# A change to a kernel

A Trainium2 kernel in raw Bass. Each change is traced through the code before it is run; then its result is given, and at the end why.

## The inputs

From the reference program:

~~~python
D_MODEL = 1024
BATCH = 1
SEQ = 1024
DEPTH = 1
DEC_BATCH = 1
DEC_SEQ = 32
PAST_LEN = 512
CHUNK = 64
D_MIX = D_MODEL
CONV_W = D_MIX // 2
CONV_GROUPS = 8
CONV_GROUP_DIM = CONV_W // CONV_GROUPS
CONV_K = 3
M_HEADS = 4
M_DV = (D_MIX - CONV_W) // M_HEADS
M_DK = M_DV // 2
D_FF = ((8 * D_MODEL // 3 + 127) // 128) * 128
N_IN = 3 * CONV_W + 2 * M_HEADS * M_DK + 2 * M_HEADS * M_DV + 2 * M_HEADS
EPS = 1e-6
kernel_name = 'hybrid_conv_mlstm_macaron_stream_step'
_drawn_inputs = setup_inputs
def setup_inputs(seed: int = 0) -> dict:
    key = jax.random.key(seed)
    ks = jax.random.split(key, 32)
    nrm = lambda k, shape, s: jax.random.normal(k, shape, jnp.float32) * s
    gain = lambda k, shape: 1.0 + 0.05 * jax.random.normal(k, shape, jnp.float32)
    b_f = jnp.linspace(3.0, 6.0, M_HEADS, dtype=jnp.float32)[None, :] + nrm(ks[13], (DEPTH, M_HEADS), 0.1)
    return {
        'x_prompt': nrm(ks[0], (BATCH, SEQ, D_MODEL), 1.0),
        'x_sample': nrm(ks[1], (DEC_BATCH, DEC_SEQ, D_MODEL), 1.0),
        'cache_conv': nrm(ks[2], (DEPTH, DEC_BATCH, CONV_K - 1, CONV_W), 1.0),
        'state_C': nrm(ks[3], (DEPTH, DEC_BATCH, M_HEADS, M_DK, M_DV), 0.1),
        'state_n': jnp.abs(nrm(ks[4], (DEPTH, DEC_BATCH, M_HEADS, M_DK), 0.5)),
        'state_m': nrm(ks[5], (DEPTH, DEC_BATCH, M_HEADS), 0.5),
        'ffn1_norm': gain(ks[6], (DEPTH, D_MODEL)),
        'ffn1_w_gate': nrm(ks[7], (DEPTH, D_MODEL, D_FF), D_MODEL ** -0.5),
        'ffn1_w_up': nrm(ks[8], (DEPTH, D_MODEL, D_FF), D_MODEL ** -0.5),
        'ffn1_w_down': nrm(ks[9], (DEPTH, D_FF, D_MODEL), D_FF ** -0.5),
        'mix_norm': gain(ks[10], (DEPTH, D_MODEL)),
        'w_in': nrm(ks[11], (DEPTH, D_MODEL, N_IN), D_MODEL ** -0.5),
        'b_igate': nrm(ks[12], (DEPTH, M_HEADS), 0.1),
        'b_fgate': b_f,
        'conv_w': nrm(ks[14], (DEPTH, CONV_K, CONV_W), 0.5),
        'conv_b': nrm(ks[15], (DEPTH, CONV_W), 0.01),
        'g_conv': gain(ks[16], (DEPTH, CONV_GROUPS, CONV_GROUP_DIM)),
        'g_mlstm': gain(ks[17], (DEPTH, M_HEADS, M_DV)),
        'w_out': nrm(ks[18], (DEPTH, D_MIX, D_MODEL), D_MIX ** -0.5),
        'ffn2_norm': gain(ks[19], (DEPTH, D_MODEL)),
        'ffn2_w_gate': nrm(ks[20], (DEPTH, D_MODEL, D_FF), D_MODEL ** -0.5),
        'ffn2_w_up': nrm(ks[21], (DEPTH, D_MODEL, D_FF), D_MODEL ** -0.5),
        'ffn2_w_down': nrm(ks[22], (DEPTH, D_FF, D_MODEL), D_FF ** -0.5),
        'final_norm': gain(ks[23], (D_MODEL,)),
    }
def setup_inputs(seed=0):
    import zlib
    import numpy as np
    out = dict(_drawn_inputs(seed))
    spreads = {}
    factors = {'state_C': 3.776, 'state_m': 3.798, 'conv_b': 7.932, 'g_mlstm': 3.979, 'ffn2_norm': 3.574}
    for name, (base, spread) in spreads.items():
        noise = np.random.default_rng([zlib.crc32(name.encode()), seed]).standard_normal(out[name].shape)
        drawn = base * np.exp(spread * noise) if base else spread * noise
        out[name] = __import__('jax').numpy.asarray(drawn.astype(out[name].dtype))
    for name, factor in factors.items():
        out[name] = (out[name] * factor).astype(out[name].dtype)
    return out
~~~

## The kernel

This version passes the check below. Parts that the changes do not touch are left out, as marked.

~~~python
import numpy as np
import concourse.bass as bass
from concourse import mybir
from contextlib import ExitStack
FP32 = mybir.dt.float32
FP32R = mybir.dt.float32r
BF16 = mybir.dt.bfloat16
ALU = mybir.AluOpType
ACT = mybir.ActivationFunctionType
D_MODEL = 1024
SEQ = 1024
DEC_SEQ = 32
TOKENS = SEQ + DEC_SEQ
P = 128
KT = D_MODEL // P
D_FF = ((8 * D_MODEL // 3 + 127) // 128) * 128
FT = D_FF // P
BLOCKS = 3
BLK = TOKENS // BLOCKS
# ... lines 20 to 24 left out
DK = DV // 2
# ... lines 26 to 35 left out
def block_columns(b):
    return slice(b * BLK, (b + 1) * BLK)
# ... lines 38 to 48 left out
    sh.squared = sh.sem("squared")
    sh.square_added = sh.sem("square_added")
    sh.stats_done = sh.sem("stats_done")
    sh.root_step = sh.sem("root_step")
    sh.root_ready = sh.sem("root_ready")
    sh.roots_spread = sh.sem("roots_spread")
    sh.scaled = sh.sem("scaled")
    sh.norm_high = sh.sem("norm_high")
    sh.norm_low = sh.sem("norm_low")
# ... lines 58 to 73 left out
def norm_squares(act, sh, n, ready, before):
    for k in range(KT):
        act.wait_ge(ready, before + k + 1)
# ... lines 77 to 99 left out
    for i, at in enumerate(PIECE_AT):
        last = pe.matmul(bank[:, i:i + 1], sh.norm.square_sum[:, at:at + P],
                         sh.mean_all[:, 0:1], start=True, stop=True)
    last.then_inc(sh.stats_done, 1)
def norm_spread(pe, sh, n, bank):
    pe.wait_ge(sh.root_ready, n + 1)
    for i, at in enumerate(PIECE_AT):
        new = max(0, i * P - at)
        last = pe.matmul(bank[:, at + new:at + P], sh.norm.roots[:, i:i + 1].to_broadcast([P, P]),
# ... lines 109 to 112 left out
    if n:
        dve.wait_ge(sh.root_ready, n)
    dve.tensor_scalar(sh.norm.means, bank[:, 0:PIECES], EPS, None, ALU.add).then_inc(sh.root_step, 1)
def norm_roots_dve(dve, sh, n, bank):
    dve.wait_ge(sh.roots_spread, n + 1)
    if n:
# ... lines 119 to 125 stand in the diff
                          stored(sh.in_hi[:, i % KT, block_columns(n % BLOCKS)].bitcast(FP32)), ALU.subtract
                          ).then_inc(sh.norm_low, 1)
    for k in range(KT):
        i = n * KT + k
        if also is not None:
            also(k)
        if i >= 3:
            dve.wait_ge(sh.norm_low, i - 2)
        dve.scalar_tensor_tensor(sh.norm.normed[:, i % 3, :], sh.x[:, k, block_columns(n % BLOCKS)],
                                 sh.vectors[:, gain + k:gain + k + 1], sh.norm.inv_rms[:, :],
# ... lines 136 to 141 stand in the diff
        i = n * KT + k
        if also is not None:
            also(k)
        act.wait_ge(sh.scaled, i + 1)
        act.activation(stored(sh.in_hi[:, k, block_columns(n % BLOCKS)]), by_parity(sh.norm.normed[:, i % 3, :]), ACT.Copy
                       ).then_inc(sh.norm_high, 1)
def products(pe, out, w_hi, w_lo, in_hi, in_lo, first=True, last=True, low_ready=None, resumed=False):
    in_hi, in_lo = streamed(in_hi), streamed(in_lo)
    if resumed:
        pe.matmul(out, w_hi, in_hi, start=False, stop=False, skip_group_check=True)
        pe.matmul(out, w_hi, in_lo, start=False, stop=False, skip_group_check=True)
        return pe.matmul(out, w_lo, in_hi, start=False, stop=last, skip_group_check=True)
    pe.matmul(out, w_hi, in_hi, start=first, stop=False)
    if low_ready is not None:
        pe.matmul(out, w_lo, in_hi, start=False, stop=False)
        pe.wait_ge(*low_ready)
        return pe.matmul(out, w_hi, in_lo, start=False, stop=last)
    pe.matmul(out, w_hi, in_lo, start=False, stop=False)
    return pe.matmul(out, w_lo, in_hi, start=False, stop=last)
KINDS = ("gate", "up", "down")
SLOT = {("gate", 0): 0, ("up", 0): 1, ("gate", 1): 2, ("up", 1): 3, ("down", 0): 4, ("down", 1): 5}
FIRST_TILES = (("gate", 0), ("up", 0), ("gate", 1), ("up", 1), ("down", 0), ("down", 1))
def wide_buffers(sh, sb, over=lambda n, shape, dt: None, weights_first=False):
    sh.eighth_tokens = over("eighth_tokens", [P, D_MODEL], FP32)
    def more(a, kind):
        tiles = sb(f"{kind}_more", [P, 3, D_MODEL], FP32 if kind == "raw" else FP32R)
# ... lines 168 to 179 left out
    sh.w_loaded = {w: [sh.sem(f"ffn_{w}_loaded{j}") for j in range(2)] for w in KINDS}
    sh.ffn_w_high = {w: sh.sem(f"ffn_{w}_high") for w in KINDS}
    sh.ffn_w_low = {w: sh.sem(f"ffn_{w}_low") for w in KINDS}
def ffn_weights(sh, base, w_gate, w_up, w_down):
    f = Shared()
    f.base = base
    f.view = {"gate": w_gate.rearrange("(k p) n -> p k n", p=P), "up": w_up.rearrange("(k p) n -> p k n", p=P),
              "down": w_down.rearrange("(f p) n -> p f n", p=P)}
    f.loaded, f.high, f.low = sh.w_loaded, sh.ffn_w_high, sh.ffn_w_low
    return f
def weight_load(sp, sh, f, w, tile, j, slots=SLOT):
# ... lines 191 to 197 left out
def weight_high(act, sh, f, w, j, pair, slots=SLOT):
    act.wait_ge(f.loaded[w][j], pair * 16 + (f.base * 16 + 16))
    act.activation(sh.w_hi[SLOT[w, j]], sh.raw[slots[w, j]], ACT.Copy).then_inc(f.high[w], 1)
def weight_low(dve, sh, f, w, j, pair, slots=SLOT):
    dve.wait_ge(f.high[w], pair * 2 + (f.base * 2 + j + 1))
    dve.tensor_tensor(sh.w_lo[SLOT[w, j]], sh.raw[slots[w, j]], sh.w_hi[SLOT[w, j]].bitcast(FP32),
                      ALU.subtract).then_inc(f.low[w], 1)
def hidden_buffers(nc, name, ctx):
    return [ctx.enter_context(nc.sbuf_tensor(f"{name}_{n}", [P, 2, BLK], dt))
# ... lines 207 to 209 left out
def ffn_phase(nc, sh, name, f, own_norm, gain, out_norm, out_gain, following=None, hidden_tensors=None, head=None, tail=None):
    with ExitStack() as ctx:
        silu, hidden, h_hi, h_lo = hidden_tensors or hidden_buffers(nc, name, ctx)
        gate_bank, up_bank, down_bank = sh.bank[0:2], sh.bank[2:4], sh.bank[4:8]
        s = Shared()
        s.gate_done = sh.sem(f"{name}_gate_done")
        s.up_done = sh.sem(f"{name}_up_done")
# ... lines 217 to 220 left out
        s.down_done = sh.sem(f"{name}_down_done")
        s.x_added = sh.sem(f"{name}_x_added")
        sh.x_added = s.x_added
        block = sh.block
        PAIRS_F = FT // 2
# ... lines 226 to 232 left out
        def _(sp):
# ... lines 234 to 242 left out
        def _(pool):
# ... lines 244 to 251 left out
        def _(act):
# ... lines 253 to 308 left out
        def _(dve):
# ... lines 310 to 328 left out
            def body(pair, first, last):
                for b in range(BLOCKS):
# ... lines 331 to 358 left out
                    if last and b:
                        add_down(r, b, range(4))
                        norm_roots_dve(dve, sh, out_norm + b - 1, gate_bank[0])
                        def between(k):
                            add_down(r, b, LAST_ADDS[b].get(k, ()))
                            if b == 2 and k == 5:
                                following.late_low(dve)
# ... lines 366 to 374 left out
        def _(pe):
# ... lines 376 to 404 left out
            def down(pair, r, b, first, last):
# ... lines 406 to 449 left out
PLAIN = 2
PRODUCTS = ("x11", "s2", "s1", "s3", "x12", "x22", "s4")
DOWN_RAW = {**SLOT, ("down", 0): SLOT["gate", 0], ("down", 1): SLOT["gate", 1]}
TILE_OF = {0: (1, 1), 1: (0, 0), 2: (0, 1), 3: (1, 0)}
def last_ffn_phase(nc, sh, f, own_norm, gain, tail):
    PAIRS_F = FT // 2
    HALF = KT // 2
    block = sh.block
    bank = sh.bank
    hidden, h_hi, h_lo = sh.four
    silu_four = sh.silu_four
    base = f.base
    s = Shared()
    s.gate_done = sh.sem("ffn2_gate_done")
    s.up_done = sh.sem("ffn2_up_done")
# ... lines 465 to 468 left out
    s.down_done = sh.sem("ffn2_down_done")
    s.x_added = sh.sem("ffn2_x_added")
    sh.x_added = s.x_added
    q = Shared()
    q.product_done = sh.sem("seven_product_done")
    q.first_copied = sh.sem("seven_first_copied")
    q.summed = sh.sem("seven_summed")
    q.t_made = sh.sem("weight_sum_made")
    q.t_high = sh.sem("weight_sum_high")
    q.t_low = sh.sem("weight_sum_low")
    q.s_step = sh.sem("input_sum_step")
    q.s_high = sh.sem("input_sum_high")
    gate_bank, up_bank, down_bank = bank[0:2], bank[2:4], bank[4:8]
    seven_banks = {"gate": (bank[2], bank[0], bank[1]), "up": (bank[3], bank[4], bank[5])}
    seven_down = (bank[6], bank[7], bank[0], bank[1])
    last_silu = hidden[:, 2:4, :]
    inputs = {"x11": [(sh.in_hi[:, k, block_columns(0)], sh.in_lo[:, k, block_columns(0)]) for k in range(HALF)],
# ... lines 486 to 491 left out
    def w_halves(w, j, half):
        cols = slice(half * 512, (half + 1) * 512)
        return sh.w_hi[SLOT[w, j]][:, cols], sh.w_lo[SLOT[w, j]][:, cols]
    def t_halves(i):
        t = sh.t_halves[(0, 1, 2, 1)[i]]
        return t[:, 0, :], t[:, 1, :]
    def weights_of(w, name):
        return {"x11": lambda: w_halves(w, 0, 0), "x12": lambda: w_halves(w, 0, 1), "s4": lambda: w_halves(w, 1, 1),
                "s1": lambda: t_halves(0), "s2": lambda: t_halves(1), "s3": lambda: t_halves(2),
                "x22": lambda: t_halves(3)}[name]()
    done_at = {name: i + 1 for i, name in enumerate(PRODUCTS)}
# ... lines 503 to 511 stand in the diff
    def _(sp):
        def load(w, tile_pair, slots):
            for j in range(2):
                weight_load(sp, sh, f, w, tile_pair * 2 + j, j, slots)
        def pair_loads(pair, number, seven, next_tile, last):
            if not (isinstance(number, int) and number == 0):
                sp.wait_ge(f.low["gate"], number * 2 + (base * 2 + 2))
                if seven:
                    sp.wait_ge(q.t_made, kind_index(pair, "gate") * 4 + 4)
                load("down", pair, DOWN_RAW)
            if last:
                return
            if not (isinstance(number, int) and number == 0):
                sp.wait_ge(f.low["down"], number * 2 + (base * 2 + 2))
            else:
                sp.wait_ge(f.low["gate"], base * 2 + 2)
            load("gate", next_tile, SLOT)
            sp.wait_ge(f.low["up"], number * 2 + (base * 2 + 2))
            if seven:
                sp.wait_ge(q.t_made, kind_index(pair, "up") * 4 + 4)
            load("up", next_tile, SLOT)
        for pair in range(PLAIN):
# ... lines 534 to 543 left out
    def _(pool):
# ... lines 545 to 549 left out
    def _(act):
        def t_high(w, i, kind, first=False):
            work, hi, _ = t_parts(i)
            act.wait_ge(q.t_made, kind * 4 + T_MADE[i])
            if i == 3:
                act.wait_ge(q.product_done, kind * 7 + done_at["s2"])
            elif not first:
                act.wait_ge(q.product_done, kind * 7 + (done_at[{0: "s1", 1: "x22", 2: "s3"}[i]] - 7))
            act.activation(hi, work, ACT.Copy).then_inc(q.t_high, 1)
        def hidden_act(step, j, silu, middle=None):
# ... lines 560 to 562 left out
            if middle is not None:
                middle()
            act.wait_ge(s.hidden_ready, step[1] + (j + 1))
            if not (isinstance(step[1], int) and step[1] == 0):
                act.wait_ge(s.down_done, step[2])
            act.activation(stored(h_hi[:, j, :]), by_parity(hidden[:, j, :]), ACT.Copy).then_inc(s.hidden_high, 1)
        def highs(w, number, before):
# ... lines 570 to 584 stand in the diff
                step = (r * 2, r * 2, r * 8)
# ... lines 586 to 613 stand in the diff
            def first_copy(w, kind, into):
                act.wait_ge(q.product_done, kind * 7 + 1)
                if w == "gate":
                    act.wait_ge(s.hidden_ready, tiles)
                else:
                    act.wait_ge(s.hidden_low, tiles)
                act.activation(into[:, 2, :], seven_banks[w][0][:, 0:BLK], ACT.Copy).then_inc(q.first_copied, 1)
            def silu(i):
                if i == 1:
                    act.wait_ge(q.product_done, kg * 7 + done_at["x12"])
                    act.activation(silu_four[:, 1, :], seven_banks["gate"][0][:, 0:BLK], ACT.Silu
                                   ).then_inc(s.silu_ready, 1)
                else:
                    act.wait_ge(q.summed, kg * 5 + {0: 3, 2: 4, 3: 5}[i])
                    act.activation(silu_four[:, i, :], silu_four[:, i, :], ACT.Silu).then_inc(s.silu_ready, 1)
            def high(i):
# ... lines 630 to 662 stand in the diff
        def alone(pair, tiles, last):
            number = pair + PAIRS_F
            step = (pair * 2 + PLAIN * 4, number * 2 + PAIRS_F * 2, pair * 8 + PAIRS_F * 16)
            highs("down", number, (s.down_done, step[2]))
            def next_highs():
                if not last:
                    act.wait_ge(s.up_done, step[0] + 1)
                    weight_high(act, sh, f, "gate", 0, number + 1)
                    weight_high(act, sh, f, "up", 0, number + 1)
# ... lines 672 to 679 left out
            if not last:
                act.wait_ge(s.up_done, step[0] + 2)
# ... lines 682 to 689 left out
    def _(dve):
        def t_make(w, i, kind):
            w11, w21 = (sh.raw[SLOT[w, 0]][:, h * 512:(h + 1) * 512] for h in range(2))
            w12, w22 = (sh.raw[SLOT[w, 1]][:, h * 512:(h + 1) * 512] for h in range(2))
            work = t_parts(i)[0]
            a, c = {0: (w12, w11), 1: (w22, work), 2: (w22, w12), 3: (w21, work)}[i]
            if i == 2:
                dve.wait_ge(q.t_low, kind * 4 + (T_SPLIT[2] - 4)) if not (isinstance(kind, int) and kind == 0) else None
            elif not (isinstance(kind, int) and kind == 0 and i == 0):
                dve.wait_ge(q.t_low, kind * 4 + {0: 0, 1: T_SPLIT[0], 3: T_SPLIT[1]}[i])
            dve.tensor_tensor(work, a, c, ALU.subtract).then_inc(q.t_made, 1)
        def t_low(i, kind):
            work, hi, lo = t_parts(i)
            dve.wait_ge(q.t_high, kind * 4 + T_SPLIT[i])
            dve.tensor_tensor(lo, work, hi.bitcast(FP32), ALU.subtract).then_inc(q.t_low, 1)
        def hidden_of(step, j, silu):
            dve.wait_ge(s.silu_ready, step[1] + (j + 1))
            dve.wait_ge(s.up_done, step[0] + (j + 1))
# ... lines 708 to 712 left out
            dve.tensor_tensor(stored(h_lo[:, j, :]), by_parity(hidden[:, j, :]), stored(h_hi[:, j, :].bitcast(FP32)),
                              ALU.subtract).then_inc(s.hidden_low, 1)
        def add(count, b, d, banks):
            dve.wait_ge(s.down_done, count + (d + 1))
            dve.scalar_tensor_tensor(sh.x[:, d, block_columns(b)], banks[d % 4][:, 0:BLK], 0.5,
                                     sh.x[:, d, block_columns(b)], ALU.mult, ALU.add).then_inc(s.x_added, 1)
        def own_adds_done(count):
            if not (isinstance(count, int) and count <= 0):
                dve.wait_ge(s.x_added, count)
        steps = [0]
        def step_op(out, a, c, op):
            if steps[0]:
                dve.wait_ge(q.s_step, steps[0])
            dve.tensor_tensor(out, a, c, op).then_inc(q.s_step, 1)
            steps[0] += 1
        def whole(out, name_or_pair):
            hi, lo = name_or_pair
            step_op(out, hi.bitcast(FP32), lo.bitcast(FP32), ALU.add)
        def s_low(name, k, temp, n):
# ... lines 732 to 778 stand in the diff
                if b:
# ... lines 780 to 805 stand in the diff
                dve.wait_ge(q.product_done, kind * 7 + product)
                dve.tensor_tensor(out, bank_part[:, 0:BLK], other, ALU.add).then_inc(q.summed, 1)
            def a16(w, kind, into):
                dve.wait_ge(q.first_copied, kind + 1)
                if w == "gate":
# ... lines 811 to 813 left out
                sum_op(kind, 1, into[:, 3, :], seven_banks[w][1], into[:, 2, :], done_at["s2"])
            def both22(w, kind, into):
                sum_op(kind, 2, into[:, 0, :], seven_banks[w][1], into[:, 2, :], done_at["s3"])
                dve.wait_ge(q.summed, kind * 5 + 2)
                sum_op(kind, 3, into[:, 0, :], seven_banks[w][2], into[:, 0, :], done_at["s1"])
            def c21(w, kind, into):
                sum_op(kind, 4, into[:, 2, :], seven_banks[w][1], into[:, 2, :], done_at["x22"])
            def c12(w, kind, into):
                sum_op(kind, 5, into[:, 3, :], seven_banks[w][2], into[:, 3, :], done_at["s4"])
            def hidden_make(i):
                dve.wait_ge(s.silu_ready, tiles + (i + 1))
                if i == 1:
                    dve.wait_ge(q.product_done, ku * 7 + done_at["x12"])
                    dve.wait_ge(s.hidden_low, tiles)
                    up = seven_banks["up"][0][:, 0:BLK]
                else:
                    dve.wait_ge(q.summed, ku * 5 + {0: 3, 2: 4, 3: 5}[i])
                    up = hidden[:, i, :]
                dve.tensor_tensor(hidden[:, i, :], silu_four[:, i, :], up, ALU.mult).then_inc(s.hidden_ready, 1)
            def low(i):
# ... lines 834 to 901 stand in the diff
            count = number * 8 + PAIRS_F * 8
            for j in range(2):
                weight_low(dve, sh, f, "down", j, number, DOWN_RAW)
            hidden_of(step, 0, last_silu)
            tail.scales(dve, tiles)
            if not last:
                weight_low(dve, sh, f, "gate", 0, number + 1)
                weight_low(dve, sh, f, "up", 0, number + 1)
            hidden_of(step, 1, last_silu)
            own_adds_done(count)
# ... lines 912 to 927 left out
    def _(pe):
# ... lines 929 to 935 left out
        def down_half(bank_, j, i, d, first, last, low_ready=None):
# ... lines 937 to 939 left out
        def down(count, tiles, order, banks, number, weights, free=None):
            pe.wait_ge(f.low["down"], number * 2 + (base * 2 + 2)) if weights else None
            for n, (j, i) in enumerate(order):
                pe.wait_ge(s.hidden_high, tiles + (i + 1))
                for d in range(4):
# ... lines 945 to 951 left out
                    if n == 1:
                        done.then_inc(s.down_done, 1)
# ... lines 954 to 961 left out
        for pair in range(PLAIN):
# ... lines 963 to 982 left out
        def seven(pair, first):
            tiles, count = pair * 4, pair * 16
            for w in ("gate", "up"):
                kind = kind_index(pair, w)
                a, bb, dd = seven_banks[w]
                where = {"x11": a, "x12": a, "s2": bb, "s3": bb, "x22": bb, "s1": dd, "s4": dd}
                begins = ("x11", "s2", "s1")
                pe.wait_ge(f.low[w], pair * 2 + (base * 2 + 2))
                for name in PRODUCTS:
                    if name == "s2":
                        pe.wait_ge(q.t_low, kind * 4 + T_SPLIT[1])
                        if w == "gate":
                            pe.wait_ge(s.x_added, count - 1)
                            if first:
                                pe.wait_ge(q.s_step, S_EARLY_STEPS)
                    if name == "s1" and w == "gate":
                        pe.wait_ge(s.x_added, count)
                    if name == "s3":
                        if first and w == "gate":
                            pe.wait_ge(q.s_step, S_STEPS)
                        pe.wait_ge(q.summed, kind * 5 + 1)
                    if name == "x12":
                        pe.wait_ge(q.first_copied, kind + 1)
                    if name == "x22":
                        pe.wait_ge(q.summed, kind * 5 + 2)
                        pe.wait_ge(q.t_low, kind * 4 + 4)
                    if name == "s4":
                        pe.wait_ge(q.summed, kind * 5 + 3)
                    hi, lo = weights_of(w, name)
                    for k in range(HALF):
                        col = slice(k * P, (k + 1) * P)
                        done = products(pe, where[name][:, 0:BLK], hi[:, col], lo[:, col], *inputs[name][k],
                                        k == 0 and name in begins,
                                        k == HALF - 1, resumed=name not in begins)
                    done.then_inc(q.product_done, 1)
            drain(down(count, tiles, ((1, 0), (0, 2)), seven_down, pair, True))
            drain(down(count + KT, tiles, ((0, 1), (1, 3)), seven_down, pair, False))
# ... lines 1020 to 1022 left out
        def alone(pair, first, tiles, last):
            number = pair + PAIRS_F
# ... lines 1025 to 1042 left out
                    if tiles and (w, j) == ("gate", 0):
# ... lines 1044 to 1057 left out
TOKEN_TILES = SEQ // P + 1
TILE_TOKENS = [P] * (SEQ // P) + [DEC_SEQ]
BLOCK_LAST_TILE = [((b + 1) * BLK - 1) // P for b in range(BLOCKS)]
def head_phase(nc, sh, x_prompt, x_sample, vector_rows, f, eighth):
    with ExitStack() as ctx:
        first = ctx.enter_context(nc.sbuf_tensor("first_tokens", [P, 3, D_MODEL], FP32))
        seventh = ctx.enter_context(nc.sbuf_tensor("seventh_tokens", [P, D_MODEL], FP32))
        rows = ctx.enter_context(nc.sbuf_tensor("vector_rows", [V_END, P], FP32))
        sums = ctx.enter_context(nc.sbuf_tensor("token_sums", [P, 2 * TOKEN_TILES], FP32))
# ... lines 1067 to 1081 left out
    high = sh.sem("first_high")
    h.low = low = sh.sem("first_low")
# ... lines 1084 to 1100 left out
        for view, at in part:
            engine.dma_start(rows[at:at + view.shape[0], :], view).then_inc(vec_in, 16)
    @block.sync
    def _(sp):
# ... lines 1105 to 1119 left out
    def _(pool):
# ... lines 1121 to 1130 left out
        for t in range(TOKEN_TILES):
            pool.wait_ge(squares_summed, t + 1)
            part = slice(0, TILE_TOKENS[t])
# ... lines 1134 to 1166 left out
    def _(pe):
# ... lines 1168 to 1252 left out
    def _(dve):
# ... lines 1254 to 1301 left out
    def _(act):
# ... lines 1303 to 1344 left out
def final_norm(nc, sh, gain_row, y_prompt, y_sample, small):
    t_ = Shared()
    TILES = SEQ // P + 1
    count = [P] * (SEQ // P) + [DEC_SEQ]
    gain = sh.norm.normed[:, :, :].rearrange("p a n -> p (a n)")[:, 0:D_MODEL]
    sums, roots, minus_half = small("y_sums", 2 * TILES), small("y_roots", TILES), small("y_minus_half", 1)
# ... lines 1351 to 1378 left out
        if (w, j) == ("gate", 0) and tiles:
            turn_both(pe, tiles[0])
        if (w, j) == ("up", 0) and len(tiles) > 1:
# ... lines 1382 to 1413 left out
        for at in turn_order[10:]:
# ... lines 1415 to 1456 left out
def shared_tensors(nc, ctx):
    def sb(n, shape, dt):
        return ctx.enter_context(nc.sbuf_tensor(n, shape, dt))
    sh = Shared()
    sh.sem = lambda name: ctx.enter_context(nc.semaphore(name))
    sh.bank = [ctx.enter_context(nc.psum_tensor(f"bank{i}", [P, 512], FP32)) for i in range(8)]
# ... lines 1463 to 1466 left out
        sh.s4_hi = over("s4_hi", [P, KT // 2, BLK], FP32R)
        sh.s4_lo = over("s4_lo", [P, KT // 2, BLK], FP32R)
        sh.silu_four = over("silu_four", [P, 4, BLK], FP32)
    sh.x = sb("x", [P, 12, TOKENS], FP32)
    sh.in_hi = sb("in_hi", [P, KT, TOKENS], FP32R)
    sh.in_lo = sb("in_lo", [P, KT, TOKENS], FP32R)
    sh.raw_first = sb("raw", [P, 3, D_MODEL], FP32)
    sh.w_hi_first = sb("w_hi", [P, 3, D_MODEL], FP32R)
    sh.w_lo_first = sb("w_lo", [P, 3, D_MODEL], FP32R)
    sh.raw, sh.w_hi, sh.w_lo = ([a[:, i, :] for i in range(3)]
                                for a in (sh.raw_first, sh.w_hi_first, sh.w_lo_first))
    sh.vectors = sb("vectors", [P, V_END], FP32)
    sh.ident = sb("ident", [P, P], FP32)
    sh.mean_all = sb("mean_all", [P, P], FP32)
    sh.mean_group = sb("mean_group", [P, P], FP32)
    sh.head_row = sb("head_row", [P, HEADS, P], FP32R)
    sh.pair_rows = sb("pair_rows", [P, PAIRS, P], FP32R)
    sh.gate_bias = sb("gate_bias", [36, 1], FP32)
    sh.minus_half = sb("minus_half", [P, 1], FP32)
    sh.max_before = sb("max_before", [HEADS, GROUPS], FP32)
# ... lines 1487 to 1491 left out
    m.loaded = [sh.sem(f"mix_loaded{i}") for i in range(3)]
# ... lines 1493 to 1500 left out
    def high(act, slot):
        act.activation(sh.w_hi[slot], sh.raw[slot], ACT.Copy).then_inc(m.w_high, 1)
    def low(dve, slot, tile):
        dve.wait_ge(m.w_high, tile + 1)
        dve.tensor_tensor(sh.w_lo[slot], sh.raw[slot], sh.w_hi[slot].bitcast(FP32), ALU.subtract
                          ).then_inc(m.w_low, 1)
    m.load, m.high, m.low = load, high, low
# ... lines 1508 to 1545 left out
    o.loaded = [sh.sem(f"out_loaded{i}") for i in range(3)]
    o.high = sh.sem("out_w_high")
    o.low = sh.sem("out_w_low")
# ... lines 1549 to 1589 left out
    def add(dve, b, d):
        i = b * KT + d
        dve.wait_ge(o.done, i + 1)
        x = sh.x[:, d, block_columns(b)]
        dve.tensor_tensor(x, x, sh.bank[4 + i % 4][:, 0:BLK], ALU.add).then_inc(o.added, 1)
    o.w_halves, o.load, o.w_high, o.w_low, o.mix_high_of, o.mix_low_of, o.add = (
        w_halves, load, w_high, w_low, mix_high, mix_low, add)
# ... lines 1597 to 1602 left out
KINDS_COL = 3
# ... lines 1604 to 1608 left out
def mixer_phase(nc, sh, m, o, state_C, state_n, x_parked, conv_out, p_conv, p_C, p_n, p_m,
                s_conv, s_C, s_n, s_m, more_buffers):
    with ExitStack() as ctx:
        def sb(n, shape, dt=FP32):
            return ctx.enter_context(nc.sbuf_tensor(f"mix_{n}", shape, dt))
# ... lines 1614 to 1988 left out
        def _(dve):
            def low(j, tile):
                m.low(dve, (j + 1) % 3, tile)
# ... lines 1992 to 2085 left out
            def stage_b(g, n, state):
# ... lines 2087 to 2112 left out
                for p, bank in enumerate((v_bank, k_bank)):
                    for e in range(2):
                        part = slice(e * DK, (e + 1) * DK)
# ... lines 2116 to 2282 left out
        def _(pe):
# ... lines 2284 to 2323 left out
            for g in range(GROUPS):
                t0, n = (SEQ, DEC_SEQ) if g == 0 else ((g - 1) * CHUNK, CHUNK)
                for kind, r in enumerate((ROW_A, ROW_WK, ROW_ENM)):
                    at = (g * KINDS_COL + kind) * HEADS
# ... lines 2328 to 2336 left out
            def stage_a(g, t0, n):
# ... lines 2338 to 2345 left out
                for p in range(PAIRS):
                    at = (2 + p) * P
# ... lines 2348 to 2438 left out
        sh.norm = next_norm
ROW_STEPS = 24
def out_phase(nc, sh, o, f):
    block = sh.block
    before = {("gate", 0): 2, ("up", 0): 0, ("gate", 1): 1, ("up", 1): 3, ("down", 0): 4, ("down", 1): 5}
    @block.sync
    def _(sp):
# ... lines 2446 to 2449 left out
    def _(pool):
# ... lines 2451 to 2453 left out
    def _(act):
# ... lines 2455 to 2466 left out
    def _(dve):
# ... lines 2468 to 2498 left out
    def _(pe):
# ... lines 2500 to 2530 left out
def encoder_kernel(nc, args, outs):
    with ExitStack() as ctx:
        sh = shared_tensors(nc, ctx)
        sh.block = ctx.enter_context(nc.Block())
# ... lines 2535 to 2546 left out
        f1, f2 = (ffn_weights(sh, base, args[f"{n}_w_gate"], args[f"{n}_w_up"], args[f"{n}_w_down"])
# ... lines 2548 to 2550 left out
        with ExitStack() as ffn_ctx:
            def over(n, shape, dt):
                with nc.sbuf_tensor(f"ffn1_{n}", shape, dt) as lent:
                    pass
                return lent
            sh.norm = wide_buffers(sh, lambda n, shape, dt: ffn_ctx.enter_context(nc.sbuf_tensor(f"ffn1_{n}", shape, dt)),
                                   over)
            head = head_phase(nc, sh, args["x_prompt"], args["x_sample"], vector_rows, f1,
                              sh.eighth_tokens)
            ffn_phase(nc, sh, "ffn1", f1, None, None, NORM_MIX, V_MIX, m, head=head)
# ... lines 2561 to 2566 stand in the diff
            w_last = mix_ctx.enter_context(nc.sbuf_tensor("w_last", [P, CT, TOKENS], FP32R))
            o = out_weights(sh, args["w_out"], conv_out, w_last)
            def heads(ap):
                return [ap[h] for h in range(HEADS)]
            def head_columns(ap):
                return [columns(ap[h]) for h in range(HEADS)]
            def conv_rows(ap):
                return ap.rearrange("r (c p) -> (r c) p", p=P)
            def more_buffers():
                with ExitStack() as lent:
                    def over(n, shape, dt):
                        return lent.enter_context(nc.sbuf_tensor(n, shape, dt))
# ... lines 2579 to 2593 left out
            tail = final_norm(nc, sh, args["final_norm"].unsqueeze(0).to_broadcast([P, D_MODEL]), outs["y_prompt"],
                              outs["y_sample"], lambda n, w: mix_ctx.enter_context(nc.sbuf_tensor(n, [P, w], FP32)))
# ... lines 2596 to 2605 left out
def kernel(**inputs):
# ... lines 2607 to 2610 left out
        for _ in range(ones):
# ... lines 2612 to 2620 left out
    for name, shape, ones in OUTPUTS:
        outs[name] = inner(nc.dram_tensor(f"out_{name}", shape, FP32, kind="ExternalOutput").ap(), ones)
# ... lines 2623 to 2625 left out
~~~

## The check

Each version is built for the chip and then run in the instruction-level simulator with its race detector on. The run must end, and the outputs must be finite and agree with the reference within bounds. A version can fail by a data race, a semaphore race, a deadlock, NaN or inf, wrong values, a read of memory that it has not written, or a refusal by the build. The simulator fills memory that was never written with NaN and refuses most reads of bytes that still belong to an earlier tile.

## Change 1, to the kernel above

~~~diff
--- before.py
+++ after.py
@@ -119,7 +119,7 @@
         dve.wait_ge(sh.scaled, KT * n)
     dve.tensor_copy(sh.norm.inv_rms[:, :], bank[:, 0:BLK]).then_inc(sh.root_step, 1)
     dve.wait_ge(sh.root_step, 2 * n + 2)
-def norm_split_dve(dve, sh, n, gain, also=None):
+def norm_split_dve(dve, sh, n, gain, also=None, before_last=None):
     def low(i):
         dve.wait_ge(sh.norm_high, i + 1)
         dve.tensor_tensor(stored(sh.in_lo[:, i % KT, block_columns(n % BLOCKS)]), by_parity(sh.norm.normed[:, i % 3, :]),
@@ -136,6 +136,8 @@
                                  ALU.mult, ALU.mult).then_inc(sh.scaled, 1)
         if k:
             low(i - 1)
+    if before_last is not None:
+        before_last()
     low(n * KT + KT - 1)
 def norm_split_act(act, sh, n, also=None):
     for k in range(KT):
@@ -503,9 +505,10 @@
     T_MADE = {0: 1, 2: 2, 1: 3, 3: 4}
     T_SPLIT = {0: 1, 2: 2, 1: 3, 3: 4}
     S_TEMPS = (silu_four[:, 2, :], silu_four[:, 3, :], hidden[:, 2, :], hidden[:, 3, :])
+    S_THIRD = [t[:, i, :] for t in sh.third for i in range(2)]
     S_EARLY = (("s1", S_TEMPS[1]), ("s2", S_TEMPS[2]), ("s4", S_TEMPS[3]))
-    S_READY = [*(10 * k + at for k in range(HALF) for at in (3, 5, 7)), *(10 * HALF + 4 * k + 3 for k in range(HALF))]
-    S_EARLY_STEPS, S_STEPS = 10 * HALF, 14 * HALF
+    S_READY = [*(11 * k + at for k in range(HALF) for at in (3, 5, 8)), *(11 * k + 6 for k in range(HALF))]
+    S_EARLY_STEPS, S_STEPS = 11 * HALF, 12 * HALF
     def kind_index(pair, w):
         return (pair - PLAIN) * 2 + (1 if w == "up" else 0)
     @block.sync
@@ -570,15 +573,12 @@
             for j in range(2):
                 act.wait_ge(*before)
                 weight_high(act, sh, f, w, j, number, DOWN_RAW)
-        def s_highs(ks, names, first):
-            n = first
-            for k in ks:
-                for name, temp in names:
-                    act.wait_ge(q.s_step, S_READY[n])
-                    if name == "s3":
-                        act.wait_ge(s.up_done, PLAIN * 4)
-                    act.activation(inputs[name][k][0], temp, ACT.Copy).then_inc(q.s_high, 1)
-                    n += 1
+        def s_high(n):
+            k, (name, temp) = (n // 3, S_EARLY[n % 3]) if n < 3 * HALF else (n - 3 * HALF, ("s3", S_THIRD[n - 3 * HALF]))
+            act.wait_ge(q.s_step, S_READY[n])
+            if name == "s3":
+                act.wait_ge(s.up_done, PLAIN * 4)
+            act.activation(inputs[name][k][0], temp, ACT.Copy).then_inc(q.s_high, 1)
         for pair in range(PLAIN):
             for b in range(2):
                 r = pair * 2 + b
@@ -586,28 +586,26 @@
                 if pair and b == 0:
                     highs("down", pair, (s.down_done, r * 8))
                 hidden_act(step, 0, silu_four)
-                if (pair, b) == (0, 1):
-                    s_highs((0,), S_EARLY, 0)
-                if (pair, b) == (1, 0):
-                    s_highs((2,), S_EARLY, 6)
+                for n in {(1, 0): (6, 7), (1, 1): (11,)}.get((pair, b), ()):
+                    s_high(n)
                 if b:
                     act.wait_ge(s.up_done, r * 2 + 1)
                     weight_high(act, sh, f, "gate", 0, pair + 1)
                     weight_high(act, sh, f, "up", 0, pair + 1)
+                if (pair, b) == (1, 1):
+                    t_high("gate", 0, 0, True)
                 hidden_act(step, 1, silu_four)
                 if b:
                     act.wait_ge(s.up_done, r * 2 + 2)
                     weight_high(act, sh, f, "gate", 1, pair + 1)
                     weight_high(act, sh, f, "up", 1, pair + 1)
-                if (pair, b) == (0, 1):
-                    s_highs((1,), S_EARLY, 3)
-                if (pair, b) == (1, 0):
-                    s_highs((3,), S_EARLY, 9)
+                for n in {(0, 0): (0, 1, 2), (0, 1): (3, 4, 5), (1, 0): (8, 9, 10)}.get((pair, b), ()):
+                    s_high(n)
                 if (pair, b) == (1, 1):
-                    t_high("gate", 0, 0, True)
                     t_high("gate", 2, 0, True)
+                    for k in range(HALF):
+                        s_high(3 * HALF + k)
                     t_high("gate", 1, 0, True)
-                    s_highs(range(HALF), (("s3", hidden[:, 2, :]),), 12)
         def seven(pair, last):
             kg, ku = kind_index(pair, "gate"), kind_index(pair, "up")
             tiles = pair * 4
@@ -630,33 +628,45 @@
                 act.wait_ge(s.hidden_ready, tiles + (i + 1))
                 act.wait_ge(s.down_done, pair * 16)
                 act.activation(stored(h_hi[:, i, :]), by_parity(hidden[:, i, :]), ACT.Copy).then_inc(s.hidden_high, 1)
+            def one_high(w, j, number, before, slots=SLOT):
+                act.wait_ge(*before)
+                weight_high(act, sh, f, w, j, number, slots)
             first_copy("gate", kg, silu_four)
             t_high("gate", 3, kg)
-            highs("down", pair, (s.down_done, pair * 16))
+            one_high("down", 0, pair, (s.down_done, pair * 16), DOWN_RAW)
             t_high("up", 0, ku)
+            one_high("down", 1, pair, (s.down_done, pair * 16), DOWN_RAW)
             t_high("up", 2, ku)
             silu(0)
             silu(1)
             t_high("up", 1, ku)
             silu(2)
             silu(3)
+            one_high("gate", 0, pair + 1, (q.product_done, kg * 7 + 7))
             first_copy("up", ku, hidden)
+            one_high("gate", 1, pair + 1, (q.product_done, kg * 7 + 7))
             t_high("up", 3, ku)
-            highs("gate", pair + 1, (q.product_done, kg * 7 + 7))
-            if not last:
+            if last:
+                act.wait_ge(q.product_done, ku * 7 + done_at["s3"])
+                def between(k):
+                    if k in (0, 1):
+                        high(k)
+                    if k == 2:
+                        high(2)
+                        high(3)
+                    if k == 3:
+                        highs("up", pair + 1, (q.product_done, ku * 7 + 7))
+                norm_split_act(act, sh, own_norm, between)
+            else:
                 t_high("gate", 0, ku + 1)
                 t_high("gate", 2, ku + 1)
-            high(0)
-            high(1)
-            high(2)
-            if not last:
+                high(0)
+                high(1)
+                high(2)
                 t_high("gate", 1, ku + 1)
-            high(3)
-            highs("up", pair + 1, (q.product_done, ku * 7 + 7))
-            if last:
-                act.wait_ge(q.product_done, ku * 7 + done_at["s3"])
-                norm_split_act(act, sh, own_norm)
-        act.wait_ge(q.s_step, S_STEPS)
+                high(3)
+                highs("up", pair + 1, (q.product_done, ku * 7 + 7))
+        act.wait_ge(q.s_step, S_EARLY_STEPS)
         with act.Fori(PLAIN, PAIRS_F - 1) as pair:
             seven(pair, False)
         seven(PAIRS_F - 1, True)
@@ -732,47 +742,59 @@
             dve.wait_ge(q.s_high, n + 1)
             hi, lo = inputs[name][k]
             step_op(lo, temp, hi.bitcast(FP32), ALU.subtract)
-        def sums(k, n):
+        def sums(k, steps_of):
             f0, f1, f2, f3 = S_TEMPS
-            x21 = (sh.in_hi[:, k, block_columns(1)], sh.in_lo[:, k, block_columns(1)])
+            third = S_THIRD[k]
             if k == 0:
                 dve.wait_ge(sh.norm_low, KT * (NORM_FFN2 + 2))
-            whole(f0, x21)
-            whole(f1, inputs["x22"][k])
-            step_op(f1, f0, f1, ALU.add)
-            whole(f0, inputs["x11"][k])
-            step_op(f2, f1, f0, ALU.subtract)
-            whole(f3, inputs["x12"][k])
-            step_op(f3, f3, f2, ALU.subtract)
-            s_low("s1", k, f1, n)
-            s_low("s2", k, f2, n + 1)
-            s_low("s4", k, f3, n + 2)
-        def third_sums():
-            f0, _, f2, _ = S_TEMPS
-            for k in range(HALF):
-                whole(f0, (sh.in_hi[:, k, block_columns(1)], sh.in_lo[:, k, block_columns(1)]))
-                whole(f2, inputs["x11"][k])
-                step_op(f2, f2, f0, ALU.subtract)
-                s_low("s3", k, f2, 12 + k)
+            for step_ in steps_of:
+                if step_ == 1:
+                    whole(third, (sh.in_hi[:, k, block_columns(1)], sh.in_lo[:, k, block_columns(1)]))
+                if step_ == 2:
+                    whole(f1, inputs["x22"][k])
+                if step_ == 3:
+                    step_op(f1, third, f1, ALU.add)
+                if step_ == 4:
+                    whole(f0, inputs["x11"][k])
+                if step_ == 5:
+                    step_op(f2, f1, f0, ALU.subtract)
+                if step_ == 6:
+                    step_op(third, f0, third, ALU.subtract)
+                if step_ == 7:
+                    whole(f3, inputs["x12"][k])
+                if step_ == 8:
+                    step_op(f3, f3, f2, ALU.subtract)
+                if step_ == 9:
+                    s_low("s1", k, f1, 3 * k)
+                if step_ == 10:
+                    s_low("s2", k, f2, 3 * k + 1)
+                if step_ == 11:
+                    s_low("s4", k, f3, 3 * k + 2)
+        ALL = range(1, 12)
         for pair in range(PLAIN):
             for b in range(2):
                 r = pair * 2 + b
                 step = (r * 2, r * 2)
-                if pair and b == 0:
-                    for j in range(2):
-                        weight_low(dve, sh, f, "down", j, pair, DOWN_RAW)
                 hidden_of(step, 0, silu_four)
                 if (pair, b) == (0, 0):
                     norm_means_dve(dve, sh, own_norm, down_bank[0])
                     norm_roots_dve(dve, sh, own_norm, down_bank[0])
-                if (pair, b) == (0, 1):
-                    sums(0, 0)
                 if (pair, b) == (1, 0):
-                    sums(2, 6)
+                    for j in range(2):
+                        weight_low(dve, sh, f, "down", j, pair, DOWN_RAW)
+                    sums(2, range(1, 6))
+                if (pair, b) == (1, 1):
+                    sums(3, range(7, 12))
                 if b:
                     weight_low(dve, sh, f, "gate", 0, pair + 1)
+                if (pair, b) == (0, 1):
                     weight_low(dve, sh, f, "up", 0, pair + 1)
+                if (pair, b) == (1, 1):
+                    t_make("gate", 0, 0)
+                    t_make("gate", 2, 0)
                 hidden_of(step, 1, silu_four)
+                if (pair, b) == (1, 1):
+                    t_low(0, 0)
                 own_adds_done(r * 8 - 8)
                 for d in range(2):
                     add(r * 8, b, d, down_bank)
@@ -780,26 +802,29 @@
                     weight_low(dve, sh, f, "gate", 1, pair + 1)
                 for d in range(2, 4):
                     add(r * 8, b, d, down_bank)
+                if (pair, b) == (0, 1):
+                    weight_low(dve, sh, f, "up", 1, pair + 1)
                 if (pair, b) == (1, 1):
-                    t_make("gate", 0, 0)
-                    t_make("gate", 2, 0)
-                if b:
-                    weight_low(dve, sh, f, "up", 1, pair + 1)
-                for d in range(4, KT):
+                    t_make("gate", 1, 0)
+                    t_low(2, 0)
+                for d in range(4, 6):
                     add(r * 8, b, d, down_bank)
-                    if (pair, b) == (1, 1) and d == 4:
-                        t_low(0, 0)
-                        t_make("gate", 1, 0)
+                if (pair, b) == (1, 1):
+                    t_low(1, 0)
+                for d in range(6, KT):
+                    add(r * 8, b, d, down_bank)
+                if (pair, b) == (0, 0):
+                    sums(0, ALL)
                 if (pair, b) == (0, 1):
-                    sums(1, 3)
+                    sums(1, ALL)
                 if (pair, b) == (1, 0):
-                    sums(3, 9)
+                    sums(2, range(6, 12))
+                    sums(3, range(1, 7))
                 if (pair, b) == (1, 1):
-                    t_low(2, 0)
-                    t_low(1, 0)
+                    for k in range(HALF):
+                        s_low("s3", k, S_THIRD[k], 3 * HALF + k)
                     t_make("gate", 3, 0)
-                    third_sums()
-        def seven(pair, last):
+        def seven(pair, first, last):
             kg, ku = kind_index(pair, "gate"), kind_index(pair, "up")
             tiles = pair * 4
             def sum_op(kind, n, out, bank_part, other, product):
@@ -834,68 +859,90 @@
                 dve.wait_ge(s.hidden_high, tiles + (i + 1))
                 dve.tensor_tensor(stored(h_lo[:, i, :]), by_parity(hidden[:, i, :]),
                                   stored(h_hi[:, i, :].bitcast(FP32)), ALU.subtract).then_inc(s.hidden_low, 1)
+            def adds(part):
+                for i in part:
+                    add(pair * 16 + (i // KT) * KT, 1 - i // KT, i % KT, seven_down)
+            def up_lows(number):
+                for j in range(2):
+                    weight_low(dve, sh, f, "up", j, number)
+            if not first:
+                up_lows(pair)
             a16("gate", kg, silu_four)
             t_low(3, kg)
             t_make("up", 0, ku)
             t_make("up", 2, ku)
             weight_low(dve, sh, f, "down", 0, pair, DOWN_RAW)
-            weight_low(dve, sh, f, "down", 1, pair, DOWN_RAW)
             both22("gate", kg, silu_four)
             t_low(0, ku)
+            weight_low(dve, sh, f, "down", 1, pair, DOWN_RAW)
             t_make("up", 1, ku)
             t_low(2, ku)
             c21("gate", kg, silu_four)
             t_low(1, ku)
             t_make("up", 3, ku)
             c12("gate", kg, silu_four)
+            if first:
+                up_lows(pair)
+            weight_low(dve, sh, f, "gate", 0, pair + 1)
             a16("up", ku, hidden)
+            weight_low(dve, sh, f, "gate", 1, pair + 1)
             t_low(3, ku)
-            weight_low(dve, sh, f, "gate", 0, pair + 1)
-            weight_low(dve, sh, f, "gate", 1, pair + 1)
-            if not last:
+            if last:
+                both22("up", ku, hidden)
+                hidden_make(0)
+                def between(k):
+                    if k == 1:
+                        hidden_make(1)
+                        low(0)
+                    if k == 2:
+                        c21("up", ku, hidden)
+                        hidden_make(2)
+                        low(1)
+                        low(2)
+                        c12("up", ku, hidden)
+                        hidden_make(3)
+                    if k == 3:
+                        own_adds_done(pair * 16)
+                        adds(range(1))
+                        low(3)
+                        adds(range(1, 4))
+                    if k == 4:
+                        adds(range(4, 6))
+                    if k == 5:
+                        adds(range(6, 8))
+                    if k == 6:
+                        adds(range(8, 12))
+                    if k == 7:
+                        adds(range(12, 14))
+                norm_split_dve(dve, sh, own_norm, gain, between, lambda: adds(range(14, 16)))
+                up_lows(pair + 1)
+            else:
                 t_make("gate", 0, ku + 1)
                 t_make("gate", 2, ku + 1)
-            both22("up", ku, hidden)
-            hidden_make(0)
-            if not last:
+                both22("up", ku, hidden)
+                hidden_make(0)
                 t_low(0, ku + 1)
-            hidden_make(1)
-            low(0)
-            if not last:
+                hidden_make(1)
+                low(0)
+                t_low(2, ku + 1)
+                c21("up", ku, hidden)
+                hidden_make(2)
+                low(1)
                 t_make("gate", 1, ku + 1)
-                t_low(2, ku + 1)
-            low(1)
-            c21("up", ku, hidden)
-            hidden_make(2)
-            low(2)
-            c12("up", ku, hidden)
-            hidden_make(3)
-            if not last:
+                low(2)
+                c12("up", ku, hidden)
+                hidden_make(3)
                 t_low(1, ku + 1)
-            low(3)
-            if not last:
+                own_adds_done(pair * 16)
+                adds(range(1))
+                low(3)
+                adds(range(1, 4))
                 t_make("gate", 3, ku + 1)
-            own_adds_done(pair * 16)
-            def adds(part):
-                for i in part:
-                    add(pair * 16 + (i // KT) * KT, 1 - i // KT, i % KT, seven_down)
-            if last:
-                weight_low(dve, sh, f, "up", 0, pair + 1)
-                adds(range(2))
-                weight_low(dve, sh, f, "up", 1, pair + 1)
-                adds(range(2, 4))
-                norm_split_dve(dve, sh, own_norm, gain, lambda k: adds(range(4 + k, 5 + k)))
-                adds(range(12, 16))
-            else:
-                adds(range(4))
-                weight_low(dve, sh, f, "up", 0, pair + 1)
-                adds(range(4, 6))
-                weight_low(dve, sh, f, "up", 1, pair + 1)
-                adds(range(6, 16))
-        dve.wait_ge(q.s_step, S_STEPS)
-        with dve.Fori(PLAIN, PAIRS_F - 1) as pair:
-            seven(pair, False)
-        seven(PAIRS_F - 1, True)
+                adds(range(4, 16))
+        seven(PLAIN, True, False)
+        with dve.Fori(PLAIN + 1, PAIRS_F - 1) as pair:
+            seven(pair, False, False)
+        seven(PAIRS_F - 1, False, True)
         def alone(pair, tiles, last):
             number = pair + PAIRS_F
             step = (pair * 2 + PLAIN * 4, number * 2 + PAIRS_F * 2)
@@ -2561,6 +2608,12 @@
         with ExitStack() as mix_ctx:
             with nc.sbuf_tensor("conv_out", [P, CT, TOKENS], FP32) as conv_out:
                 pass
+            with ExitStack() as lent:
+                lent.enter_context(nc.sbuf_tensor("under_third0", [P, 6, BLK], FP32))
+                third0 = lent.enter_context(nc.sbuf_tensor("third_sum0", [P, 2, BLK], FP32))
+                lent.enter_context(nc.sbuf_tensor("under_third1", [P, 2, BLK], FP32))
+                third1 = lent.enter_context(nc.sbuf_tensor("third_sum1", [P, 2, BLK], FP32))
+                sh.third = [third0, third1]
             with ExitStack() as hidden_ctx:
                 sh.four = [hidden_ctx.enter_context(nc.sbuf_tensor(f"ffn2_{n}", [P, 4, BLK], dt))
                            for n, dt in (("hidden", FP32), ("hidden_hi", FP32R), ("hidden_lo", FP32R))]
~~~

### Trace

1. Hunks, in order.
   - `norm_split_dve` gains a `before_last` hook in front of its last `low`.
   - Constants: new `S_THIRD` (four BLK slices of `sh.third`), new `S_READY`, 11*HALF = 44 early steps and 12*HALF = 48 in all.
   - ACT: `s_highs` becomes `s_high(n)`. In the plain steps the highs move, and `t_high("gate", 0, 0, True)` moves before `hidden_act(step, 1, ...)`.
   - ACT `seven`: highs are split up, and the last trip interleaves with `norm_split_act`.
   - DVE plain steps: `sums(k, steps_of)`. `t_make("gate", 0, 0)` and `t_make("gate", 2, 0)` move before `hidden_of(step, 1, ...)`. The `up` lows of pair 2 move into `seven`.
   - DVE `seven`: new order, and the first trip is peeled.
   - Allocation: `third_sum0` and `third_sum1` overlay the start of `mix_ctx`.

2. Do the step counts agree? Each k issues 11 `step_op`s: third, f1, f1, f0, f2, third, f3, f3, then three lows. s1 is ready after 3, s2 after 5, s4 after 8 and s3 after 6, which is what `S_READY` says. The emission order is `sums(0, ALL)` to 11, `sums(1, ALL)` to 22, `sums(2, range(1, 6))` to 27, `range(6, 12)` to 33, `sums(3, range(1, 7))` to 39, `range(7, 12)` to 44. The four s3 lows then reach 48. This matches 44 and 48.

3. Does `q.s_high` keep its order? ACT issues n = 0,1,2 in (0,0), then 3,4,5 in (0,1), then 6,7 and 8,9,10 in (1,0), then 11 and 12..15 in (1,1). `s_low` waits `n + 1` with n = 3k, 3k+1, 3k+2 and 12+k, so the numbering fits.
   ACT in (1,0) needs 25 and 27 for n = 6, 7 before its second `hidden_act`. DVE has reached 27 before `hidden_of(step, 1)`, so no cycle arises. n = 11 needs 33+8 = 41, which DVE reaches in (1,1) right after `hidden_of(step, 0)`. Temps f1, f2 and f3 are rewritten only after the three `s_low`s of the previous k, each behind `q.s_high`.

4. Where does `sh.third` lie? A BLK row is 352*4 = 1408 bytes. `under_third0` takes slots 0-5, third0 slots 6-7, `under_third1` 8-9 and third1 10-11. `sh.four` starts at the same place: hidden 0-3, h_hi 4-7, h_lo 8-11. So the third sums lie in h_hi[2:4] and h_lo[2:4].
   The plain steps use j = 0, 1 only. `high(2)` in `seven` waits `s.hidden_ready`, which follows products that PE issued after `pe.wait_ge(q.s_step, S_STEPS)`; the third sums are consumed by then. The first write of slot 6 comes after `norm_roots_dve` of the third block in (0,0), hence after that block's own adds, which waited `o.done`. No fault shows; the lines that place the other overlays are left out.

5. The moved `t_make`. DVE in (1,1) now runs:
   - `hidden_of(step, 0, silu_four)`
   - `sums(3, range(7, 12))`
   - `weight_low(dve, sh, f, "gate", 0, pair + 1)`
   - `t_make("gate", 0, 0)`
   - `t_make("gate", 2, 0)`
   - `hidden_of(step, 1, silu_four)`, `t_low(0, 0)`, adds 0 and 1
   - `weight_low(dve, sh, f, "gate", 1, pair + 1)`

   Which bytes does `t_make("gate", 0, 0)` read? `{0: (w12, w11)}`: w11 is in `sh.raw[SLOT["gate", 0]]`, slot 0, and w12 is in `sh.raw[SLOT["gate", 1]]`, slot 2. `t_make("gate", 2, 0)` reads w22 and w12, both in slot 2.

6. Who tells DVE that slot 2 holds gate tile j = 1 of pair 2? Inside `t_make`, i = 0 with kind 0 fails `elif not (... kind == 0 and i == 0)`, so there is no wait. For i = 2 with kind 0 the expression yields None, again no wait.
   The preceding `weight_low` j = 0 waits `f.high["gate"]` at 2*2 + base*2 + 1 = base*2 + 5. ACT raises that after `act.wait_ge(f.loaded["gate"][0], 2*16 + ...)`, the semaphore of j = 0 alone. `loaded["gate"][1]` is another semaphore (`for j in range(2)`).
   ACT waits on it only in `weight_high(act, sh, f, "gate", 1, pair + 1)`, which stands after `hidden_act(step, 1, ...)`. That call waits `s.hidden_ready` step[1]+2, which DVE raises in `hidden_of(step, 1)`, later than both `t_make`s. So the acknowledgement of the j = 1 load cannot reach DVE by ACT before the reads.

7. Is there another path? In the old order `weight_low("gate", 1, 2)` stood before `t_make("gate", 0, 0)` and closed this. The waits of `sums(3, range(7, 12))` are on `q.s_step` and on `q.s_high` up to 12. ACT's `s_high(11)` comes before any high of pair 2. PE's products in (1,1) use pair 1's split weights.
   The loads share SP's queue, but the Trainium skill's DMA page says completion is not FIFO per issuing engine and only a DMA's full semaphore count shows that its data landed. So even j = 0 landed says nothing of j = 1. SP's plain loop and the body of `weight_load` are left out, yet no wait of SP could order DVE behind that DMA unless DVE heard of it.
   Slot 2 was also `DOWN_RAW["down", 1]` for pair 1, so a late DMA leaves down weights there. Two DVE reads of slot 2 are unordered with the DMA write into it.

8. Does `seven` repeat it? `t_make("gate", 0, ku + 1)` follows `weight_low` gate 0 and gate 1, so it is closed. `t_make("up", 0, ku)` in the peeled trip precedes `up_lows(pair)`. But ACT had done `weight_high` up 1 of pair 2 before `s_high(12)`, and DVE waited for that in `s_low("s3", ...)`, so it too is ordered. In later trips `up_lows(pair)` opens the trip.

9. Does the last `seven` deadlock? ACT k = 0: `high(0)` waits `hidden_make(0)`, issued before `norm_split_dve`. DVE k = 1: `hidden_make(1)`, then `low(0)` behind `high(0)`. ACT k = 1: `high(1)` behind `hidden_make(1)`. DVE k = 2: `low(2)` needs `high(2)`, which ACT issues at k = 2 once scaled reached 2; DVE gave that at k = 1. `high(3)` needs `hidden_make(3)`, in the same DVE block after `low(2)`. The adds from k = 3 need PE's down with hidden tiles 0 and 2, whose lows are done. No cycle. `first`'s `up_lows` come after gate's seventh product, and PE asks for them only at the start of up.

10. Weighing: counts, temps, overlay and the last trip close. The moved `t_make("gate", 0, 0)` and `t_make("gate", 2, 0)` lost the wait that covered raw slot 2. The values may well be right in a simulated run where the DMA lands early, but the missing order holds on every schedule, so the race detector should report the DVE read against the DMA load. The forecast is a data race.

Verdict before the run: it fails with a data race (chance of passing: 6 in 100).

### Result

The version failed with a data race.

~~~text
RaceCondition: Single-core race (core 0)
READ(raw) without proper synchronization with prior op WRITE(raw) that updates ffn_gate_loaded1 to 224, but this READ only waited on ffn_gate_loaded1 >= 208. The prior op is SDMA packets on HWDGE queue of SP (qSPDynamicHW) engines 0,1,2,3,4,5,6,7,8,9,10,11,12,13,14,15 (#163 on engine 0).
Prior Instruction I-7666 :  SP DMACopy out=[dt.float32@raw_set+2048:[[3072, 128], [128, 8], [1, 128]]] in=[dt.float32@in_ffn2_w_gate_set+640:[[2816, 128], [360448, 8], [1, 128]]] queue=qSPDynamicHW mode=Copy oob_is_err=True cce_op=AluOpType.bypass single_packet=False ant_dge_precooked=True  update:S[ffn_gate_loaded1]+=16
Current Instruction I-8588 : DVE TensorTensor out=[dt.float32@t_work_set:[[1024, 128], [1, 512]]] in=[dt.float32@raw_set+2048:[[3072, 128], [1, 512]], dt.float32@raw_set:[[3072, 128], [1, 512]]] op=AluOpType.subtract  update:S[weight_sum_made]++1
~~~

## Trying a fix

Steps 5 to 7 of the trace found this. In I-8588, `t_make("gate", 0, 0)` reads `raw_set+2048`, the bytes that I-7666 loads. DVE holds `ffn_gate_loaded1` at 208, pair 1's count; pair 2 needs 2*16 + 11*16 + 16 = 224. A wait on that count before both early `t_make`s is needed.

~~~diff
--- before.py
+++ after.py
@@ -791,4 +791,5 @@
                     weight_low(dve, sh, f, "up", 0, pair + 1)
                 if (pair, b) == (1, 1):
+                    dve.wait_ge(f.loaded["gate"][1], (pair + 1) * 16 + (base * 16 + 16))
                     t_make("gate", 0, 0)
                     t_make("gate", 2, 0)
~~~

The wait covers both early reads of slot 2 and keeps the moved order. SP releases that load after the down lows of pair 1, which DVE issued in (1, 0), so no cycle should arise. The next increment of the semaphore follows pair 2's lows and hence the wait. The up reads are ordered through `q.s_high`. The remaining risk is a second race hidden by this one, in the overlay of the third sums or the earlier temporaries, whose placement is partly left out. Chance of passing: 82 in 100.

The patched version passed the check.

The run confirms the cause and shows that nothing else in change 1 fails this check; it was not run on a chip. The wait cures the fault and orders no more than the two reads of slot 2 need; it gives up only the DVE's freedom to run ahead of that load. No other printed place needs it. The forecast's account of when SP releases the load rests partly on the left-out calls of `pair_loads`.

## Why change 1 failed

Only a full increment, not a part of it, shows that a DMA's data has landed, and completion is not FIFO per issuing engine: so the skill's DMA page. Before the change, `weight_low` of gate 1 stood ahead of both `t_make`s, and its wait on `f.high["gate"]` carried ACT's wait for the j = 1 load to the DVE. By that page a chip could read old bytes of slot 2 as well (not run).

The trace in hindsight. The forecast was right, and by the true cause. Steps 5 to 7 decided it.

One step is false. Step 9: "The adds from k = 3 need PE's down with hidden tiles 0 and 2". That holds for adds 0 to 7; adds 8 to 15, at k = 6, at k = 7 and in `before_last`, need `((0, 1), (1, 3))`, tiles 1 and 3. Their lows are issued by k = 3, so the conclusion stands.

The wait of step 4's "which waited `o.done`" is printed in `add` of the out weights; that the third block's adds come before the plain steps, and step 7's "PE's products in (1,1) use pair 1's split weights", rest on left-out lines. The patched version keeps the overlay and the last trip, so the doubt of step 4 closes for the simulator; the message closes that of step 7, since it shows that no path had brought the new count to the DVE.

To carry over. When a read of a DMA-loaded buffer is moved ahead of another consumer of it, find the wait that proves that very load: where each tile has its own load semaphore, a wait reached through the semaphore of a neighbouring tile whose load was issued earlier proves nothing of it.
